# A change to a kernel

A Trainium2 kernel in raw Bass. Each change is traced through the code before it is run; then its result is given, and at the end why.

## The inputs

From the reference program:

~~~python
D_MODEL = 2048
BATCH = 1
SEQ = 256
DEPTH = 1
DA_HEADS = 4
DA_HD = 64
DA_W = DA_HEADS * 2 * DA_HD
SW_HEADS = 8
SW_KV = 2
SW_HD = 64
WINDOW = 128
SW_QW = SW_HEADS * SW_HD
SW_KW = SW_KV * SW_HD
MB_HEADS = 8
MB_HD = 64
MB_W = MB_HEADS * MB_HD
MB_BLOCK = 256
MB_TOPK = 3
MB_CHUNK = 32
Q_BLOCK = 128
N_BUCKETS = 32
MAX_DIST = 128
N_ATT_HEADS = DA_HEADS + SW_HEADS + MB_HEADS
N_BRANCH = 3
IN_W = 3 * DA_W + SW_QW + 2 * SW_KW + 3 * MB_W + N_BRANCH * D_MODEL
D_FF = 5632
CONV_W = 3
EPS = 1e-6
DEPTH_2 = 2
N_MIXERS = 2
GRID_W = 64
N_META = 16
NORM_EPS = 1e-6
ATTN_HEADS = 16
ATTN_KV_HEADS = 8
ATTN_GROUP = ATTN_HEADS // ATTN_KV_HEADS
ATTN_HEAD_DIM = 128
ATTN_WIDTH = ATTN_HEADS * ATTN_HEAD_DIM
ATTN_KV_WIDTH = ATTN_KV_HEADS * ATTN_HEAD_DIM
ATTN_IN = 2 * ATTN_WIDTH + 2 * ATTN_KV_WIDTH
ROPE_THETA = 10000.0
ROPE_AXIS_DIM = ATTN_HEAD_DIM // 2
GLA_HEADS = 4
GLA_KEY_DIM = D_MODEL // 2
GLA_VALUE_DIM = D_MODEL
GLA_HEAD_K = GLA_KEY_DIM // GLA_HEADS
def setup_inputs(seed=0):
    out = dict(first_inputs(seed))
    for name, value in second_inputs(seed + 1).items():
        if name != "x":
            out[name + "_2"] = value
    return out
def setup_inputs(seed=0):
    import zlib
    import numpy as np
    out = dict(_drawn_inputs(seed))
    spreads = {}
    factors = {'sinks': 4.641,
     'post_ffn_g': 3.465,
     'post_norm_2': 3.469,
     'attn_q_norm_2': 8.0,
     'attn_k_norm_2': 8.0,
     'gla_gk_bias_2': 2.671,
     'gla_o_norm_2': 6.124}
    for name, (base, spread) in spreads.items():
        noise = np.random.default_rng([zlib.crc32(name.encode()), seed]).standard_normal(out[name].shape)
        drawn = base * np.exp(spread * noise) if base else spread * noise
        out[name] = __import__('jax').numpy.asarray(drawn.astype(out[name].dtype))
    for name, factor in factors.items():
        out[name] = (out[name] * factor).astype(out[name].dtype)
    return out
~~~

## The kernel

This version passes the check below. Parts that the changes do not touch are left out, as marked.

~~~python
import math
from contextlib import ExitStack
import numpy as np
import concourse.bass as bass
from concourse import mybir
F32 = mybir.dt.float32
F32R = mybir.dt.float32r
ALU = mybir.AluOpType
ACT = mybir.ActivationFunctionType
AX = mybir.AxisListType
P = 128
D = 2048
# ... lines 13 to 15 left out
T2 = TB + TM
AS = 320
EPS = 1e-6
# ... lines 19 to 21 left out
N_BUCKETS, MAX_DIST = 32, 128
# ... lines 23 to 25 left out
FT = D_FF // P
# ... lines 27 to 31 left out
GL_HEADS, GL_K, GL_V, GL_RANK, GL_CHUNK = 4, 256, 512, 16, 64
GL_NORMALIZER = 16.0
KT = 8
UNIT = 1024
RAW, RING, LEAD = 8, 4, 3
# ... lines 37 to 41 left out
TRIPS, UNITS, CHUNKS, U0, C0 = {}, {}, {}, {}, {}
_u = _c = 0
for _name, _trips, _units, _chunks in STREAM:
    TRIPS[_name], UNITS[_name], CHUNKS[_name], U0[_name], C0[_name] = _trips, _units, _chunks, _u, _c
# ... lines 46 to 51 left out
PAR = {}
# ... lines 53 to 68 left out
    half = N_BUCKETS // 2
# ... lines 70 to 93 left out
def two_blocks_kernel(nc, A, out):
    ctx = ExitStack()
    with ctx:
        place_at = [(nc.sbuf_base + 31) // 32 * 32]
        def sb(name, shape, dt=F32, at_=None):
            size = int(np.prod(shape[1:])) * 4
            off = place_at[0] if at_ is None else at_
            t = nc.alloc_sbuf_tensor_at(name, shape, dt, offset=off)
            if at_ is None:
                place_at[0] = off + (size + 31) // 32 * 32
            return t
        def sem(name):
            return ctx.enter_context(nc.semaphore(name))
# ... lines 107 to 114 left out
        xstat = sb("xstat", [P, 4, 2])
# ... lines 116 to 124 left out
        xtok = sb("xtok", [P, 2, D], at_=cum_at)
# ... lines 126 to 128 left out
        tmp_at = place_at[0]
        tmp = sb("tmp", [P, 4, T2])
        probT_more = sb("probT_more", [P, 2, 384], at_=tmp_at)
# ... lines 132 to 137 stand in the diff
            off, made = R2 if base is None else base, []
            for name, shape, dt in parts:
                made.append(sb(name, shape, dt, at_=off))
# ... lines 141 to 169 left out
        XN_AT = [R2, R2 + 4 * 3 * D, R2 + 4 * (24 * T2 + 3 * 1024), R2 + 4 * (16 * T2 + 3 * D)]
# ... lines 171 to 174 left out
        xnorm = [xn] + [sb(f"xn{b}", [P, 2, D], at_=XN_AT[b]) for b in (1, 2, 3)]
        (yT,) = region(("yT", [P, KD, T2], F32))
# ... lines 177 to 189 left out
        (gqk, v3, v3m, gg, maskf, maskb, reset, vt3, qdec, kinv, kendf, kendb, kfar, kback, sc, osq3, scm) = region(
            ("gqk", [P, 16, T2], F32), ("v3", [P, 2, D], F32), ("v3m", [P, D], F32R), ("gg", [P, KD, TB], F32), ("maskf", [P, P], F32),
            ("maskb", [P, P], F32), ("reset", [P, T2], F32), ("vt3", [P, 2, 4, T2], F32), ("qdec", [P, 2, 2, TB], F32),
            ("kinv", [P, 2, 2, TB], F32), ("kendf", [P, 2, T2], F32), ("kendb", [P, 2, TB], F32), ("kfar", [P, 2, 240], F32),
            ("kback", [P, 2, 192], F32), ("sc", [P, 2, TB], F32), ("osq3", [P, 4, TB], F32), ("scm", [P, TB], F32R))
# ... lines 195 to 198 left out
        up_w = sb("up_w", [2 * GL_RANK, 2, KT * P], F32, at_=up_at)
# ... lines 200 to 209 left out
        bank = ctx.enter_context(nc.psum_tensor("bank", [P, 8, 512], F32))
# ... lines 211 to 273 left out
        whi_ready, wlo_ready, tile_pass, acc_free = map(sem, "whi_ready wlo_ready tile_pass acc_free".split())
# ... lines 275 to 277 left out
        xn_ready, xn_turned, par_turned, par_ready, meta_taken = map(
# ... lines 279 to 288 left out
        s_ready, s_biased, max_ready, max_sink, p_ready, sink_ready, sum_sink, inv_sum, p_second, p_scaled, \
            p_turned, pT_ready, o_ready, o_free, yhi_ready, a_summed, a_root, a_rstd, \
            a_normed, ya_hi, y_done = map(
                sem, "s_ready s_biased max_ready max_sink p_ready sink_ready sum_sink inv_sum p_second p_scaled "
                     "p_turned pT_ready o_ready o_free yhi_ready a_summed a_root a_rstd "
                     "a_normed ya_hi y_done".split())
        mix_two, mix_hi, mix_sum = map(sem, "mix_two mix_hi mix_sum".split())
# ... lines 296 to 309 stand in the diff
                     "o3_ready o3_sq o3_sum o3_root o3_rstd o3_scaled z3_ready z3hi".split())
        gain_in, out_made, stored = map(sem, "gain_in out_made stored".split())
# ... lines 312 to 315 left out
            lo_tiles += tiles
# ... lines 317 to 327 stand in the diff
            if b == 2:
                return yn2[:, c0 // P:(c0 + n) // P, tt * P:(tt + 1) * P]
            return (yn1 if b == 1 else yn3)[:, tt, c0:c0 + n].rearrange("p (k f) -> p k f", f=P)
        def gain_rows(b, c0, n):
# ... lines 332 to 337 stand in the diff
            return 2 * (c % 2) + tt + (4 if b == 3 else 0)
# ... lines 339 to 475 left out
        def _(act):
            def split(u, i=0, n=0):
                if not under(u, i, n, N_UNITS) and isinstance(i, int):
                    return
# ... lines 480 to 491 stand in the diff
                        read_out(i, chunk, U0[ph] + j, n)
                    if after:
                        after(i, j)
            def stream(ph, read_out, split_before=0):
                first = 1 if split_before else 0
                if split_before:
                    trip(ph, 0, read_out, split_before=split_before)
                if TRIPS[ph] <= 2:
                    for i in range(first, TRIPS[ph]):
                        trip(ph, i, read_out)
                else:
                    with act.Fori(first, TRIPS[ph]) as i:
                        trip(ph, i, read_out)
            def passed(u, tile, i, n):
                act.wait_ge(tile_pass, at(4 * u + tile, i, 4 * n))
            def tiles_to(dst_of, func=ACT.Copy, T=TB):
                def read_out(i, chunk, u, n):
# ... lines 509 to 537 left out
            def start_step(i, j):
# ... lines 539 to 550 left out
                if j == 8:
                    act.wait_ge(par_turned, PAR_GROUPS + 1)
# ... lines 553 to 560 stand in the diff
                        passed(u, 2 * tt + 2, i, n)
                        rows_squared(b, 2 * i + chunk, tt)
                return read_out
            def y_mean(b, tt):
                act.wait_ge(y_sum, 2 * (b - 1) + tt + 1)
                act.activation(xstat[:, 0, tt:tt + 1], xstat[:, 0, tt:tt + 1], ACT.Sqrt, bias=eps, scale=1.0 / D).then_inc(y_root, 1)
            def x_square(b, tt, half):
                c0 = half * (D // 2)
                act.wait_ge(x_updated, x_updates(b, tt, c0 + D // 2))
                act.activation(xnorm[b][:, tt, c0:c0 + D // 2], xtok[:, tt, c0:c0 + D // 2], ACT.Square,
                               accum_out=xstat[:, 2 + tt, half:half + 1]).then_inc(xs_squared, 1)
            def x_mean(b, tt):
                act.wait_ge(xs_sum, 2 * (b - 1) + tt + 1)
                act.activation(xstat[:, 1, tt:tt + 1], xstat[:, 1, tt:tt + 1], ACT.Sqrt, bias=eps, scale=1.0 / D)\
                   .then_inc(xs_root, 1)
            def norm_hi(b, g):
                act.wait_ge(xn_turned, KD // 2 * b + g + 1)
                for k in (2 * g, 2 * g + 1):
                    act.activation(ha(ahi, k, 0, TB), turned(k), ACT.Identity, scale=par[:, G_PRE[b] + k:G_PRE[b] + k + 1])\
                       .then_inc(hhi_ready, 1)
# ... lines 581 to 588 left out
            def beside_up(i, j):
# ... lines 590 to 593 left out
                if j == 1:
                    x_square(1, 0, 0)
                    x_square(1, 1, 0)
                if j in (2, 3):
                    x_square(1, j - 2, 1)
# ... lines 599 to 617 stand in the diff
                if n == 1:
                    act.wait_ge(acc_free, 4 * (C0["aout"] + 4))
                if n == 2:
                    act.wait_ge(m_made, 2)
                act.activation(sqm[:, :, :], src, ACT.Square).then_inc(m_root, 1)
# ... lines 623 to 630 left out
            def branch_step(m):
                if m < 24:
# ... lines 633 to 638 left out
                    for q, (c0, c1) in enumerate(((0, P), (P, 384))):
                        act.activation(prob[:, m % 4, c0:c1], sbias[:, m % 2, c0:c1], ACT.Exp, bias=nmax[:, m, q:q + 1],
                                       accum_out=ssum[:, m, q:q + 1]).then_inc(p_ready, 1)
# ... lines 642 to 658 left out
                def after(i, j):
                    m = step_beside(ph, i, j)
                    if m is not None:
                        branch_step(m)
                    if ph == "gates" and i == 1:
                        branch_norm(j)
                return after
            def branch_norm(j):
                if j == 3:
                    act.wait_ge(o_free, DA_HEADS)
                    act.activation(osq[:, :, :], osb[:, :, :], ACT.Square).then_inc(a_root, 1)
                    for c in range(2):
                        act.wait_ge(a_summed, c + 1)
                        act.activation(ors[:, 2 * c:2 * c + 2, :], bank[:, 4 + c, :].rearrange("p (h t) -> p h t", h=2), ACT.Sqrt,
                                       bias=eps, scale=1.0 / P).then_inc(a_root, 1)
# ... lines 674 to 701 left out
            def gates_out(i, chunk, u, n):
                for t in range(4):
                    passed(u, t + 1, i, n)
                    act.activation(gate[:, bass.ds(i * 4 + t, 1), :], bank[:, t:t + 1, 0:TB], ACT.Sigmoid,
                                   bias=par[:, bass.ds(i * 4 + (PAR["b_gate"] + t), 1)]).then_inc(acc_free, 1)
# ... lines 707 to 736 left out
            def up_out(i, chunk, u, n):
                if isinstance(i, int) and chunk == 0:
                    rows_spread()
                for t in range(4):
                    r = (t % 2) + (t // 2) * FT + 2 * chunk
                    act.wait_ge(up_scaled, at(4 * chunk + t + 1, i, 8))
                    act.activation(cv[:, t, :], bank[:, 4 * chunk + t, 0:TB], ACT.Identity,
                                   bias=par[:, bass.ds(i * 4 + (PAR["conv_b"] + r), 1)],
                                   scale=par[:, bass.ds(i * 4 + (PAR["conv_w"] + 2 * 2 * FT + r), 1)]).then_inc(tap2, 1)
                for t in range(2):
                    act.wait_ge(acc_free, at(4 * (C0["up"] + chunk) + t + 1, i, 8))
                    act.activation(cv[:, t, :], cv[:, t, :], ACT.Gelu_apprx_tanh).then_inc(gelu_done, 1)
            trip("up", 0, up_out, after=beside_up)
            with act.Fori(1, TRIPS["up"]) as i:
                trip("up", i, up_out)
# ... lines 752 to 759 stand in the diff
                        passed(u, t + 1, i, n)
                        act.activation(dst[:, bass.ds(i * 4 + t, 1), 0:T], bank[:, t:t + 1, 0:T], func, scale=scale)\
                           .then_inc(acc_free, 1)
                return read_out
            def qk_norm(i, j):
                p, late = divmod(j, 2)
                if not late:
# ... lines 767 to 769 left out
                    act.activation(sq2[:, p % 2:p % 2 + 1, :], qk2[:, bass.ds(i * 4 + (p - 4), 1), :], ACT.Square)\
                       .then_inc(qk_sq, 1)
            def qk_late(i, j):
                p, late = divmod(j, 2)
                if not late:
                    act.wait_ge(qk_sum, at(p - 3, i, 4))
                    act.activation(rs2[:, p % 2, :], bank[:, 4 + p % 2, 0:T2], ACT.Sqrt, bias=eps, scale=1.0 / AT_HD)\
                       .then_inc(qk_root, 1)
            qk_out = feature_out(qk2, T2, ACT.Copy)
            def beside_first_qk(i, j):
                if j < 4:
# ... lines 781 to 787 stand in the diff
                trip("aqk", i, qk_out, qk_norm, qk_late)
            def values(s):
                for n, step in enumerate(VALUE_STEPS):
# ... lines 791 to 799 left out
            def attend(s):
                h, second = divmod(s, 2)
                for q in parts_of(s):
                    rows = parts_rows(q)
# ... lines 804 to 806 left out
                    act.activation(probs(h, q), bank[0:rows, (4, 5, 4)[q], 0:T2], ACT.Exp,
                                   bias=nm2[0:rows, h, q:q + 1], accum_out=sum2[0:rows, h, q:q + 1]).then_inc(p2_ready, 1)
# ... lines 809 to 835 left out
            def before_aout(i, j):
                if (i, j) == (0, 0):
                    act.wait_ge(tile_pass, 4 * U0["aout"])
                    for h in range(FIRST_GATED, 8):
                        gated_hi(h)
            def beside_aout(i, j):
# ... lines 842 to 844 left out
                if (i, j) == (0, 2):
                    load_gain(3, A["post_norm_2"], 0, gain_rows(3, 0, D))
# ... lines 847 to 856 stand in the diff
                if j == 1:
# ... lines 858 to 864 left out
            q_out = feature_out(gqk, TB, ACT.Copy, GL_K ** -0.5)
# ... lines 866 to 881 stand in the diff
            for i in range(2, TRIPS["gqk"]):
                trip("gqk", i, feature_out(gqk, T2, ACT.Copy), after=up_high)
            def lr_out(i, chunk, u, n):
                passed(u, 4, i, n)
                act.activation(lrT[0:R, :], bank[0:R, 0, 0:T2], ACT.Copy)
                act.activation(lrT[R:2 * R, :], bank[0:R, 0, 0:T2], ACT.Copy).then_inc(up_hi, 1)
            stream("lr", lr_out)
            def log_decay(g, j):
                a = zabs[:, g % 2, :, :]
                if j == 0:
                    for t in range(4):
# ... lines 893 to 896 left out
                        act.activation(zabs[:, g % 2, t, :], bank[:, 4 + t, 0:T2], ACT.Abs,
                                       bias=par[:, PAR["gla_gk_bias_2"] + n:PAR["gla_gk_bias_2"] + n + 1]).then_inc(z_abs, 1)
# ... lines 899 to 975 left out
            def rows_out(i, chunk, u, n):
                for tt in range(2):
                    passed(u, 2 * tt + 2, i, n)
                    c = 2 * i + chunk
                    act.activation(orow[:, tt, 512 * c:512 * c + 512], bank[:, 2 * chunk + tt, :], ACT.Square,
                                   accum_out=ysum[:, tt, c:c + 1]).then_inc(y_squared, 1)
# ... lines 982 to 986 left out
        def _(dve):
            def split(u, i=0, n=0):
                if not under(u, i, n, N_UNITS) and isinstance(i, int):
                    return
                dve.wait_ge(whi_ready, at(u + 1, i, n))
# ... lines 992 to 1003 stand in the diff
                        read_out(i, chunk, U0[ph] + j, n)
                    if after:
                        after(i, j)
            def stream(ph, read_out=None, split_before=0):
                first = 1 if split_before else 0
                if split_before:
                    trip(ph, 0, read_out, split_before=split_before)
                if TRIPS[ph] <= 2:
                    for i in range(first, TRIPS[ph]):
                        trip(ph, i, read_out)
                else:
                    with dve.Fori(first, TRIPS[ph]) as i:
                        trip(ph, i, read_out)
# ... lines 1017 to 1043 left out
            def start_step(i, j):
# ... lines 1045 to 1054 left out
                if j == 8:
# ... lines 1056 to 1063 left out
                    dve.wait_ge(lam_ready, 4)
                    dve.tensor_scalar(lam[:, 3:4], lam[:, 2:3], -LAM_INIT, None, ALU.add).then_inc(lam_ready, 1)
# ... lines 1066 to 1072 stand in the diff
                    y.then_inc(y_gained, 1)
                else:
                    y.then_inc(acc_free, 2)
            def y_summed(b, tt):
                dve.wait_ge(y_squared, 8 * (b - 1) + 6 + tt + 1)
                dve.tensor_reduce(xstat[:, 0, tt:tt + 1], ynsum[:, tt, :], AX.X, ALU.add).then_inc(y_sum, 1)
            def y_inverse(b, tt):
                n = 2 * (b - 1) + tt + 1
# ... lines 1081 to 1097 stand in the diff
                n = 2 * b + tt + 1
                dve.wait_ge(xs_root, n)
                dve.reciprocal(xstat[:, 1, tt:tt + 1], xstat[:, 1, tt:tt + 1]).then_inc(xs_rstd, 1)
                dve.wait_ge(xs_rstd, n)
                dve.tensor_scalar(rxdiag[:, tt * P:(tt + 1) * P], ident[:, :], xstat[:, 1, tt:tt + 1], None, ALU.mult)\
# ... lines 1103 to 1116 left out
            def beside_up(i, j):
# ... lines 1118 to 1124 left out
                if j == 4:
                    for tt in range(2):
                        x_summed(1, tt)
                if j == 5:
                    for tt in range(2):
                        x_inverse(1, tt)
# ... lines 1131 to 1143 stand in the diff
                dve.wait_ge(hhi_ready, KD * b + 2 * g + 2)
# ... lines 1145 to 1172 stand in the diff
                        for tt in range(2):
                            rows_gained(b, 2 * i + chunk, tt)
                return read_out
            def meta_sum(n):
                dve.wait_ge(m_root, 2 * n + 1)
                dve.tensor_reduce(mstat[:, 0, :], sqm[:, :, :].rearrange("p k t -> p t k"), AX.X, ALU.add).then_inc(m_rstd, 1)
# ... lines 1179 to 1254 left out
                def after(i, j):
                    m = step_beside(ph, i, j)
                    if m is not None:
                        branch_step(m)
                    if ph == "gates" and i == 1:
                        branch_norm(j)
# ... lines 1261 to 1306 left out
            def up_out(i, chunk, u, n):
                if isinstance(i, int) and chunk == 0:
                    dve.wait_ge(rx_row, 1)
                for t in range(4):
                    dve.wait_ge(tile_pass, at(4 * u + 2 * t - 2, i, 4 * n))
                    rows = bank[:, 4 * chunk + t, 0:TB]
                    dve.tensor_tensor(rows, rows, rxrow[:, 0:TB], ALU.mult).then_inc(up_scaled, 1)
                for t in range(4):
                    r = (t % 2) + (t // 2) * FT + 2 * chunk
                    for back in (1, 2):
                        dve.wait_ge((tap2, tap1)[back - 1], at(4 * chunk + t + 1, i, 8))
                        tap = par[:, bass.ds(i * 4 + (PAR["conv_w"] + (2 - back) * 2 * FT + r), 1)]
                        dve.scalar_tensor_tensor(cv[:, t, back:TB], bank[:, 4 * chunk + t, 0:TB - back], tap,
                                                 cv[:, t, back:TB], ALU.mult, ALU.add).then_inc((tap1, acc_free)[back - 1], 1)
                for t in range(2):
                    dve.wait_ge(gelu_done, at(2 * chunk + t + 1, i, 4))
                    dve.wait_ge(acc_free, at(4 * (C0["up"] + chunk) + t + 3, i, 8))
                    dve.wait_ge(act_ready, at(LO["ff"] + 2 * chunk, i, 4))
                    dve.tensor_tensor(pr[:, t, :], cv[:, t, :], cv[:, 2 + t, :], ALU.mult).then_inc(ff_prod, 1)
# ... lines 1326 to 1333 stand in the diff
                    if not under(p - 5, i, 4, 0):
                        qk_rotate(p - 1, i)
                    return
                dve.wait_ge(qk_root, at(p - 3, i, 4))
                dve.reciprocal(rs2[:, p % 2, :], rs2[:, p % 2, :]).then_inc(qk_rstd, 1)
# ... lines 1339 to 1357 left out
            def attend(s):
                h, second = divmod(s, 2)
                for q in parts_of(s):
                    rows = parts_rows(q)
# ... lines 1362 to 1392 left out
                                      v2m[0:TM, i * 512:(i + 1) * 512].bitcast(F32), ALU.subtract).then_inc(v_low, 1)
# ... lines 1394 to 1400 stand in the diff
            trip("av", 0, after=lambda i, j: qk_norm(TRIPS["aqk"], j))
# ... lines 1402 to 1418 left out
            def before_aout(i, j):
# ... lines 1420 to 1422 left out
            def beside_aout(i, j):
                if i == 0 and j < 2:
                    for h in range(8 + 4 * j, 12 + 4 * j):
                        gated_low(h)
# ... lines 1427 to 1435 stand in the diff
                if j == 2:
                    meta_inverse(1)
                    y = yT[:, :, TB:T2]
# ... lines 1439 to 1459 left out
            def lr_out(i, chunk, u, n):
                dve.wait_ge(up_hi, 2)
                dve.tensor_tensor(lrT[2 * R:3 * R, :], bank[0:R, 0, 0:T2], lrT[0:R, :].bitcast(F32), ALU.subtract)\
                   .then_inc(acc_free, 4)
            stream("lr", lr_out)
# ... lines 1465 to 1471 stand in the diff
                        dve.wait_ge(z_abs, n + 1)
                        dve.tensor_scalar(cum[:, n, :], bank[:, 4 + t, 0:T2], column("gla_gk_bias_2", n), 0.0, ALU.add,
                                          ALU.min).then_inc(z_min, 1)
                if j == 3:
                    dve.wait_ge(z_ln, g + 1)
# ... lines 1477 to 1524 left out
            def blocks(ap, p0, p1, c0, step, width):
                rows = ap[p0:p1, :]
# ... lines 1527 to 1610 left out
        def _(pe):
# ... lines 1612 to 1708 left out
            def rows_of_unit(ph, b, i, j):
# ... lines 1710 to 1714 left out
                for tt in range(2):
# ... lines 1716 to 1719 left out
                    for k in range(nk):
                        if c == 0 and tt == 0:
                            pe.wait_ge(act_ready, LO[("mix", "ff")[b - 1]] + k0 + k + 1)
                        for wp, ap in PASSES:
                            tokens_of = ha(src[ap], k0 + k, tt * P, P) if b == 1 else src[ap][:, k0 + k, tt * P:(tt + 1) * P]
                            mm = pe.matmul(bank[:, row_bank(b, c, tt), :], tokens_of, w[wp][:, k, :],
                                           start=begins and k == 0 and (wp, ap) == (0, 0),
                                           stop=ends and k == nk - 1 and wp == 1)
                    mm.then_inc(tile_pass, 2)
            def norm_turn(b, g):
# ... lines 1730 to 1736 stand in the diff
            def keep_busy(b, n):
                for _ in range(n):
# ... lines 1739 to 1745 stand in the diff
                pe.matmul(bank[:, 4, 0:TM], ones[:, :], mstat[:, 0, :], start=True, stop=True).then_inc(m_mean, 1)
            def branch_step(m):
                read = {0: ("qkva", 2), 4: ("qkva", 3), 8: ("kvb", 1), 16: ("qkvc", 2), 20: ("qkvc", 3)}.get(m)
                if read:
                    pe.wait_ge(acc_free, 4 * (C0[read[0]] + read[1]))
# ... lines 1751 to 1888 left out
            TOK = ((0, P), (P, P), (TB, TM))
# ... lines 1890 to 1959 left out
            def aqk_trip(i, norms=True):
                for j in range(UNITS["aqk"]):
# ... lines 1962 to 1969 stand in the diff
                aqk_trip(i)
            for i in range(TRIPS["av"]):
                for j in range(UNITS["av"]):
# ... lines 1973 to 1998 left out
            norm(3)
            def beside_gqk(j):
                if j in (1, 3):
# ... lines 2002 to 2009 stand in the diff
            pe.wait_ge(m_ready, 2)
            with pe.Fori(2, TRIPS["gqk"]) as i:
                for j in range(UNITS["gqk"]):
                    features("gqk", i, j, model(T2), T2)
# ... lines 2014 to 2139 left out
        def _(pool):
# ... lines 2141 to 2144 left out
            with pool.Fori(0, TRIPS["up"]) as i:
                for t in range(4):
                    pool.wait_ge(ff_prod, at(t + 1, i, 4))
# ... lines 2148 to 2154 stand in the diff
                pool.wait_ge(qk_normed, n + 1)
                if n >= 2:
                    pool.wait_ge(qk_done, n - 1)
                pool.tensor_tensor(nc2[:, n % 2, :], n2[:, n % 2, :], cos[:, :], ALU.mult).then_inc(qk_cos, 1)
# ... lines 2159 to 2200 left out
~~~

## The check

Each version is built for the chip and then run in the instruction-level simulator with its race detector on. The run must end, and the outputs must be finite and agree with the reference within bounds. A version can fail by a data race, a semaphore race, a deadlock, NaN or inf, wrong values, a read of memory that it has not written, or a refusal by the build. The simulator fills memory that was never written with NaN and refuses most reads of bytes that still belong to an earlier tile. The race detector takes semaphore waits and drains, with what follows from them, as order. Queue order serves between TensorE's matmuls and transposes, except in the row-tile case below; on another engine it does not order a compute instruction's write after an earlier compute instruction's read, whatever the distance. It also counts as data races, when nothing orders them, two engines on one PSUM bank and 32-partition quadrant, reads included; two matmuls from different row tiles of one tiling mode into one bank and quadrant; and two Pool instructions in which different Q7 cores both read or both write the same 16 partitions, the cores being counted from each operand's start partition. A wait on an engine's compute instruction covers its earlier compute instructions. Most reads of SBUF or PSUM bytes last written under another tensor's name are refused, padding included.

## Change 1, to the kernel above

~~~diff
--- before.py
+++ after.py
@@ -132,6 +132,8 @@
         sqm = sb("sqm", [P, KD, TM], at_=tmp_at)
         hm = sb("hm", [P, KD, TM], at_=tmp_at + KD * TM * 4)
         mstat = sb("mstat", [P, 2, TM], at_=tmp_at + 2 * KD * TM * 4)
+        xpart = sb("xpart", [P, 2, 3, 4], at_=tmp_at + 3 * T2 * 4)
+        xterm = sb("xterm", [P, 2, 3], at_=tmp_at + 3 * T2 * 4 + 96)
         R2 = place_at[0] + (128 - place_at[0]) % 256
         LIMIT = nc.sbuf_usable_end
         def region(*parts, base=None):
@@ -296,14 +298,15 @@
         rx_diag, rx_spread, rx_row, up_scaled = map(sem, "rx_diag rx_spread rx_row up_scaled".split())
         tap2, tap1, gelu_done, ff_prod, ffhi_ready = map(
             sem, "tap2 tap1 gelu_done ff_prod ffhi_ready".split())
-        rope_in, qk_sq, qk_sum, qk_root, qk_rstd, qk_normed, qk_cos, qk_sin, qk_done = map(
-            sem, "rope_in qk_sq qk_sum qk_root qk_rstd qk_normed qk_cos qk_sin qk_done".split())
+        const_in, x_terms = sem("const_in"), sem("x_terms")
+        qk_sq, qk_sum, qk_root, qk_rstd, qk_normed, qk_cos, qk_sin, qk_done = map(
+            sem, "qk_sq qk_sum qk_root qk_rstd qk_normed qk_cos qk_sin qk_done".split())
         qk_turned = [sem("qk_turned0"), sem("qk_turned1")]
         s2_ready, max2_ready, p2_ready, inv2, p2_scaled, p2_turned, pT2_act, pT2_dve, o2_ready, o2_taken, z2_ready, v2_turned, v2_taken, \
             z2hi = map(sem, "s2_ready max2_ready p2_ready inv2 p2_scaled p2_turned pT2_act pT2_dve o2_ready o2_taken "
                             "z2_ready v2_turned v2_taken z2hi".split())
-        x_parked, x_back, up_clear, gla_const, z_sum, z_abs, z_min, z_exp, z_ln, z_sub, cum_ready, v3_turned, v3_taken = map(
-            sem, "x_parked x_back up_clear gla_const z_sum z_abs z_min z_exp z_ln z_sub cum_ready v3_turned v3_taken".split())
+        x_parked, x_back, up_clear, z_sum, z_abs, z_min, z_exp, z_ln, z_sub, cum_ready, v3_turned, v3_taken = map(
+            sem, "x_parked x_back up_clear z_sum z_abs z_min z_exp z_ln z_sub cum_ready v3_turned v3_taken".split())
         e_q, e_k, e_d, e_dec, d_sub, q_dec, k_inv, k_end, k_far, sc_sum, x_sum, xm_sum, sc_part, sc_own, sc_ready, scm_ready, \
             o3_ready, o3_sq, o3_sum, o3_root, o3_rstd, o3_scaled, z3_ready, z3hi = map(
                 sem, "e_q e_k e_d e_dec d_sub q_dec k_inv k_end k_far sc_sum x_sum xm_sum sc_part sc_own sc_ready scm_ready "
@@ -317,11 +320,12 @@
         G_PRE = [PAR["pre_mix_g"], PAR["pre_ffn_g"], PAR["pre_norm_2"], PAR["pre_norm_2"] + KD]
         G_POST_META = PAR["post_norm_2"]
         OUT_STREAM = [None, "wout", "down", "aout"]
-        XN_PIECES = ((0, 0, D), (1, 0, 512), (1, 512, 1024), (1, 1024, D))
-        N_XN = [0, None, 3, 7]
+        N_XN = [0, None, 3, 11]
         X_PIECES = [None] + [((0, 0, 512), (1, 0, 512), (0, 512, 1024), (1, 512, 1024), (0, 1024, D), (1, 1024, D))] \
-            + [((0, 0, 1024), (0, 1024, D), (1, 0, 1024), (1, 1024, D))] * 2
-        N_XU = [None, 0, 6, 10]
+            + [tuple((tt, 512 * c, 512 * c + 512) for c in (3, 0, 1, 2) for tt in range(2))] * 2
+        N_XU = [None, 0, 6, 14]
+        N_XS = [None, 2, 6, 20]
+        N_XT = [None, None, 0, 14]
         def x_updates(b, tt, c1):
             return N_XU[b] + max(n + 1 for n, (row, _, end) in enumerate(X_PIECES[b]) if row == tt and end <= c1)
         def y_rows(b, tt, c0, n):
@@ -332,6 +336,13 @@
             if b == 2:
                 return gain2[:, c0 // P:(c0 + n) // P, 0:P]
             return (gain1 if b == 1 else gain3)[:, c0:c0 + n].rearrange("p (k f) -> p k f", f=P)
+        def squares_to(b, tt, c):
+            if b == 1 or c < 3:
+                return y_rows(b, tt, 512 * c, 512)
+            return spare_rows(b, tt)
+        def spare_rows(b, n):
+            rows = bank[:, 4 + n, :] if b == 2 else xnorm[3][:, n // 2, 512 * (n % 2):512 * (n % 2) + 512]
+            return rows.rearrange("p (k f) -> p k f", f=P)
         def x_rows(tt, c0, n):
             return xtok[:, tt, c0:c0 + n].rearrange("p (k f) -> p k f", f=P)
         def row_bank(b, c, tt):
@@ -480,12 +491,12 @@
                 ring_waits(act, None, i, u, n, landed=True)
                 c = unit_width(u, i, n)
                 act.activation(whi[:, u % RING, 0:c], raw[:, u % RAW, 0:c], ACT.Copy).then_inc(whi_ready, 1)
-            def trip(ph, i, read_out, before=None, after=None, split_before=0):
+            def trip(ph, i, read_out, before=None, after=None, split_before=0, held=0):
                 n = UNITS[ph]
                 for j in range(n):
                     if before:
                         before(i, j)
-                    if j >= split_before:
+                    if split_before <= j < n - held:
                         split(U0[ph] + j + LEAD, i, n)
                     chunk, _, ends = chunk_of(ph, j)
                     if ends and read_out:
@@ -553,8 +564,19 @@
                     act.activation(xm[:, :, :], bank[:, 4, 0:KD * TM].rearrange("p (k t) -> p k t", k=KD), ACT.Copy)\
                        .then_inc(meta_taken, 1)
             def rows_squared(b, c, tt):
-                act.activation(y_rows(b, tt, 512 * c, 512), bank[:, row_bank(b, c, tt), :].rearrange("p (k f) -> p k f", f=P),
+                if b > 1 and c == 3:
+                    act.wait_ge(xs_squared, N_XS[b] + 12)
+                act.activation(squares_to(b, tt, c), bank[:, row_bank(b, c, tt), :].rearrange("p (k f) -> p k f", f=P),
                                ACT.Square, accum_out=ynsum[:, tt, c:c + 1]).then_inc(y_squared, 1)
+            def rows_moments(b, c):
+                for tt in range(2):
+                    if b == 3:
+                        act.wait_ge(y_gained, 2 * c + tt + 1)
+                    else:
+                        act.wait_ge(acc_free, 4 * (C0[OUT_STREAM[b]] + c) + 2 * tt + 2)
+                    for q, rows in ((0, x_rows(tt, 512 * c, 512)), (2, y_rows(b, tt, 512 * c, 512))):
+                        act.wait_ge(xs_squared, N_XS[b] + 4 * c + 2 * tt + q // 2)
+                        act.activation(spare_rows(b, 0), rows, ACT.Square, accum_out=xpart[:, tt, q, c:c + 1]).then_inc(xs_squared, 1)
             def rows_out_of(b):
                 def read_out(i, chunk, u, n):
                     for tt in range(2):
@@ -599,19 +621,42 @@
                 if j == 4:
                     x_mean(1, 0)
                     x_mean(1, 1)
-            def norm(b):
+            def tail_squared(b, tt):
+                act.wait_ge(x_updated, N_XU[b] + tt + 1)
+                act.wait_ge(y_squared, 8 * b)
+                act.activation(spare_rows(b, tt), x_rows(tt, 1536, 512), ACT.Square, accum_out=xstat[:, 2 + tt, 0:1])\
+                   .then_inc(xs_squared, 1)
+            def tail_mean(b, tt):
+                act.wait_ge(xs_sum, 2 * (b - 1) + tt + 1)
+                act.wait_ge(xs_squared, N_XS[b] + 12 + tt + 1)
+                act.activation(xstat[:, 1, tt:tt + 1], xstat[:, 2 + tt, 0:1], ACT.Sqrt, bias=xterm[:, tt, 2:3], scale=1.0 / D)\
+                   .then_inc(xs_root, 1)
+            def x_normed(b, piece):
+                tt, c0, c1 = X_PIECES[b][piece]
+                act.wait_ge(xs_rstd, 2 * b + tt + 1)
+                act.wait_ge(x_updated, N_XU[b] + piece + 1)
+                act.activation(xnorm[b][:, tt, c0:c1], xtok[:, tt, c0:c1], ACT.Copy, scale=xstat[:, 1, tt:tt + 1]).then_inc(xn_ready, 1)
+            def norm(b, ph):
                 y_mean(b, 0)
-                x_square(b, 0, 0)
                 y_mean(b, 1)
-                x_square(b, 0, 1)
-                x_square(b, 1, 0)
-                x_mean(b, 0)
-                x_square(b, 1, 1)
-                x_mean(b, 1)
-                for g in range(4):
-                    norm_hi(b, g)
+                tail_squared(b, 0)
+                tail_squared(b, 1)
+                tail_mean(b, 0)
+                tail_mean(b, 1)
+                x_normed(b, 2)
+                norm_hi(b, 0)
+                norm_hi(b, 1)
+                x_normed(b, 4)
+                x_normed(b, 5)
+                split(U0[ph] + LEAD - 1)
             def later_hi(b):
-                return lambda i, j: norm_hi(b, 4 + j) if j < 4 else None
+                def after(i, j):
+                    if j < 2:
+                        for tt in range(2):
+                            x_normed(b, (6, 0)[j] + tt)
+                    if j < 6:
+                        norm_hi(b, 2 + j)
+                return after
             def meta_square(n, src):
                 if n == 0:
                     act.wait_ge(meta_taken, 1)
@@ -752,8 +797,10 @@
             act.wait_ge(tile_pass, 4 * U0["down"])
             load_gain(2, A["post_ffn_g"], 0, gain_rows(2, 0, D))
             load_roots(2)
-            stream("down", rows_out_of(2))
-            norm(2)
+            down_rows = rows_out_of(2)
+            trip("down", 0, down_rows, after=lambda i, j: rows_moments(2, 0) if j == 28 else None)
+            trip("down", 1, down_rows, after=lambda i, j: rows_moments(2, j // 24 + 1) if j in (4, 28) else None, held=1)
+            norm(2, "aqk")
             def feature_out(dst, T, func, scale=1.0):
                 def read_out(i, chunk, u, n):
                     for t in range(4):
@@ -781,7 +828,7 @@
                     norm_hi(2, 4 + j)
                 if j == 4:
                     for t, name in ((cos, "c_cos"), (sin, "c_sin")):
-                        act.dma_start(t[:, :], A[name]).then_inc(rope_in, 16)
+                        act.dma_start(t[:, :], A[name]).then_inc(const_in, 16)
             trip("aqk", 0, qk_out, after=beside_first_qk)
             trip("aqk", 1, qk_out, qk_norm, qk_late)
             with act.Fori(2, TRIPS["aqk"]) as i:
@@ -847,10 +894,12 @@
                     load_roots(3)
                 if i and j == 2:
                     turned_squares(i - 1)
+                if i and j == 5:
+                    rows_moments(3, i - 1)
             for i in range(TRIPS["aout"]):
-                trip("aout", i, feature_out(yT, T2, ACT.Copy), before_aout, beside_aout)
+                trip("aout", i, feature_out(yT, T2, ACT.Copy), before_aout, beside_aout, held=int(i == TRIPS["aout"] - 1))
             turned_squares(3)
-            norm(3)
+            norm(3, "gqk")
             def beside_gqk(i, j):
                 if j == 0:
                     meta_square(1, yT[:, :, TB:T2])
@@ -866,16 +915,16 @@
             trip("gqk", 0, q_out, after=later_hi(3))
             gain_all = bass.AP(tensor=A["post_norm_2"].tensor, offset=D, ap=[[0, P], [1, D]])
             for t, name in ((maskf, "c_mask_f"), (maskb, "c_mask_b"), (reset, "c_reset")):
-                act.dma_start(t[:, :], A[name]).then_inc(gla_const, 16)
+                act.dma_start(t[:, :], A[name]).then_inc(const_in, 16)
             act.wait_ge(up_clear, 2)
             for d in range(2):
-                act.dma_start(up_w[d * GL_RANK:(d + 1) * GL_RANK, d, :], A["gla_gk_up_2"][0, d]).then_inc(gla_const, 16)
+                act.dma_start(up_w[d * GL_RANK:(d + 1) * GL_RANK, d, :], A["gla_gk_up_2"][0, d]).then_inc(const_in, 16)
             act.dma_start(park_dram, xtok[:, :, :].rearrange("p t n -> p (t n)")).then_inc(x_parked, 16)
             trip("gqk", 1, q_out, after=beside_gqk)
             R = 2 * GL_RANK
             def up_high(i, j):
                 if (i, j) == (2, 0):
-                    act.wait_ge(gla_const, 80)
+                    act.wait_ge(const_in, 112)
                     act.activation(up_parts[0:R, :, :], up_w[:, :, :], ACT.Copy)
                 if (i, j) == (2, 3):
                     act.activation(up_parts[2 * R:3 * R, :, :], up_w[:, :, :], ACT.Copy).then_inc(up_hi, 1)
@@ -992,12 +1041,12 @@
                 c = unit_width(u, i, n)
                 dve.tensor_tensor(wlo[:, u % RING, 0:c], raw[:, u % RAW, 0:c], whi[:, u % RING, 0:c].bitcast(F32),
                                   ALU.subtract).then_inc(wlo_ready, 1)
-            def trip(ph, i, read_out=None, before=None, after=None, split_before=0):
+            def trip(ph, i, read_out=None, before=None, after=None, split_before=0, held=0):
                 n = UNITS[ph]
                 for j in range(n):
                     if before:
                         before(i, j)
-                    if j >= split_before:
+                    if split_before <= j < n - held:
                         split(U0[ph] + j + LEAD, i, n)
                     chunk, _, ends = chunk_of(ph, j)
                     if ends and read_out:
@@ -1066,7 +1115,12 @@
             def rows_gained(b, c, tt):
                 if c == 0 and tt == 0:
                     dve.wait_ge(row_gain, 16 * b)
-                dve.wait_ge(y_squared, 8 * (b - 1) + 2 * c + tt + 1)
+                if b == 1 or c < 3:
+                    dve.wait_ge(y_squared, 8 * (b - 1) + 2 * c + tt + 1)
+                elif b == 2:
+                    dve.wait_ge(tile_pass, 4 * (U0["down"] + 2 * UNITS["down"] - 1) + 2 * tt + 2)
+                else:
+                    dve.wait_ge(y_turned, 2 * c + tt + 1)
                 y = dve.tensor_tensor(y_rows(b, tt, 512 * c, 512), bank[:, row_bank(b, c, tt), :].rearrange("p (k f) -> p k f", f=P),
                                       gain_rows(b, 512 * c, 512), ALU.mult)
                 if b == 3:
@@ -1081,17 +1135,37 @@
                 dve.wait_ge(y_root, n)
                 dve.reciprocal(xstat[:, 0, tt:tt + 1], xstat[:, 0, tt:tt + 1]).then_inc(y_rstd, 1)
                 dve.wait_ge(y_rstd, n)
-            def x_update(b, tt, half):
-                c0, n = half * (D // 2), D // 2
+            def row_made(b, c, tt):
                 if b == 3:
-                    dve.wait_ge(y_gained, 6 + tt + 1)
+                    dve.wait_ge(y_gained, 2 * c + tt + 1)
                 else:
-                    dve.wait_ge(acc_free, 4 * (C0[OUT_STREAM[b]] + 3) + 2 * tt + 2)
-                dve.scalar_tensor_tensor(x_rows(tt, c0, n), y_rows(b, tt, c0, n), xstat[:, 0, tt:tt + 1], x_rows(tt, c0, n),
-                                         ALU.mult, ALU.add).then_inc(x_updated, 1)
+                    dve.wait_ge(acc_free, 4 * (C0[OUT_STREAM[b]] + c) + 2 * tt + 2)
+            def rows_crossed(b, c):
+                for tt in range(2):
+                    row_made(b, c, tt)
+                    if b == 3 or c or tt:
+                        dve.wait_ge(x_terms, N_XT[b] + 2 * c + tt)
+                    dve.scalar_tensor_tensor(spare_rows(b, 2), y_rows(b, tt, 512 * c, 512), 1.0, x_rows(tt, 512 * c, 512),
+                                             ALU.mult, ALU.mult, accum_out=xpart[:, tt, 1, c:c + 1]).then_inc(x_terms, 1)
+            def row_coefficients(b):
+                dve.wait_ge(xs_squared, N_XS[b] + 12)
+                dve.wait_ge(x_terms, N_XT[b] + 6)
+                dve.tensor_reduce(xpart[:, :, :, 3], xpart[:, :, :, 0:3], AX.X, ALU.add).then_inc(x_terms, 1)
+                dve.wait_ge(x_terms, N_XT[b] + 7)
+                for q, (by, more) in enumerate(((1.0 / D, EPS), (2.0 / D, 0.0), (1.0 / D, 0.0))):
+                    dve.tensor_scalar(xpart[:, :, q, 3], xpart[:, :, q, 3], by, more, ALU.mult, ALU.add).then_inc(x_terms, 1)
+            def row_terms(b, tt):
+                n = N_XT[b] + 10 + 2 * tt
+                r, own = xstat[:, 0, tt:tt + 1], xpart[:, tt, :, 3:4]
+                dve.wait_ge(x_terms, n)
+                dve.scalar_tensor_tensor(xterm[:, tt, 0:1], own[:, 2, :], r, own[:, 1, :], ALU.mult, ALU.add).then_inc(x_terms, 1)
+                dve.wait_ge(x_terms, n + 1)
+                dve.scalar_tensor_tensor(xterm[:, tt, 1:2], xterm[:, tt, 0:1], r, own[:, 0, :], ALU.mult, ALU.add).then_inc(x_terms, 1)
+                dve.wait_ge(x_terms, n + 2)
+                dve.tensor_scalar(xterm[:, tt, 2:3], xterm[:, tt, 1:2], EPS, None, ALU.max).then_inc(xs_sum, 1)
             def x_piece(b, piece):
                 tt, c0, c1 = X_PIECES[b][piece]
-                dve.wait_ge(acc_free, 4 * (C0[OUT_STREAM[b]] + (c1 - 1) // 512) + 2 * tt + 2)
+                row_made(b, (c1 - 1) // 512, tt)
                 dve.scalar_tensor_tensor(x_rows(tt, c0, c1 - c0), y_rows(b, tt, c0, c1 - c0), xstat[:, 0, tt:tt + 1],
                                          x_rows(tt, c0, c1 - c0), ALU.mult, ALU.add).then_inc(x_updated, 1)
             def x_inverse(b, tt):
@@ -1131,13 +1205,13 @@
             def x_summed(b, tt):
                 dve.wait_ge(xs_squared, 2 + 4 * (b - 1) + (4 if b == 1 else 2 * tt + 2))
                 dve.tensor_reduce(xstat[:, 1, tt:tt + 1], xstat[:, 2 + tt, :], AX.X, ALU.add).then_inc(xs_sum, 1)
+            def x_scale(b, tt):
+                dve.wait_ge(xs_root, 2 * b + tt + 1)
+                dve.reciprocal(xstat[:, 1, tt:tt + 1], xstat[:, 1, tt:tt + 1]).then_inc(xs_rstd, 1)
             def x_normed(b, piece):
-                tt, c0, c1 = XN_PIECES[piece]
-                if c0 == 0:
-                    n = 2 * b + tt + 1
-                    dve.wait_ge(xs_root, n)
-                    dve.reciprocal(xstat[:, 1, tt:tt + 1], xstat[:, 1, tt:tt + 1]).then_inc(xs_rstd, 1)
-                    dve.wait_ge(xs_rstd, n)
+                tt, c0, c1 = X_PIECES[b][piece]
+                dve.wait_ge(xs_rstd, 2 * b + tt + 1)
+                dve.wait_ge(x_updated, N_XU[b] + piece + 1)
                 dve.tensor_scalar(xnorm[b][:, tt, c0:c1], xtok[:, tt, c0:c1], xstat[:, 1, tt:tt + 1], None, ALU.mult)\
                    .then_inc(xn_ready, 1)
             def norm_lo(b, g):
@@ -1145,28 +1219,31 @@
                 for k in (2 * g, 2 * g + 1):
                     dve.scalar_tensor_tensor(ha(alo, k, 0, TB), turned(k), par[:, G_PRE[b] + k:G_PRE[b] + k + 1],
                                              ha(ahi, k, 0, TB).bitcast(F32), ALU.mult, ALU.subtract).then_inc(act_ready, 1)
-            def norm(b):
+            def norm(b, ph):
                 rows_gained(b, 3, 0)
                 y_summed(b, 0)
+                rows_gained(b, 3, 1)
                 y_inverse(b, 0)
-                x_update(b, 0, 0)
-                rows_gained(b, 3, 1)
                 y_summed(b, 1)
-                x_update(b, 0, 1)
+                x_piece(b, 0)
                 y_inverse(b, 1)
-                x_update(b, 1, 0)
-                x_summed(b, 0)
-                x_update(b, 1, 1)
-                x_normed(b, 0)
-                x_summed(b, 1)
-                x_normed(b, 1)
-                x_normed(b, 2)
-                for g in range(4):
-                    if g == 2:
-                        x_normed(b, 3)
-                    norm_lo(b, g)
+                x_piece(b, 1)
+                row_terms(b, 0)
+                row_terms(b, 1)
+                x_piece(b, 2)
+                x_scale(b, 0)
+                x_piece(b, 3)
+                x_scale(b, 1)
+                x_normed(b, 3)
+                x_piece(b, 4)
+                x_piece(b, 5)
+                norm_lo(b, 0)
+                norm_lo(b, 1)
+                split(U0[ph] + LEAD - 1)
+                x_piece(b, 6)
+                x_piece(b, 7)
             def later_lo(b):
-                return lambda i, j: norm_lo(b, 4 + j) if j < 4 else None
+                return lambda i, j: norm_lo(b, 2 + j) if j < 6 else None
             def rows_out_of(b):
                 def read_out(i, chunk, u, n):
                     if 2 * i + chunk < 3:
@@ -1326,8 +1403,16 @@
             trip("up", 0, up_out, after=beside_up)
             with dve.Fori(1, TRIPS["up"]) as i:
                 trip("up", i, up_out)
-            stream("down", rows_out_of(2))
-            norm(2)
+            down_rows = rows_out_of(2)
+            def beside_down(i, j):
+                c = 2 * i + j // 24 - 1
+                if j % 24 == 2 and 0 <= c < 3:
+                    rows_crossed(2, c)
+                if (i, j) == (1, 36):
+                    row_coefficients(2)
+            trip("down", 0, down_rows, after=beside_down)
+            trip("down", 1, down_rows, after=beside_down, held=1)
+            norm(2, "aqk")
             def qk_norm(i, j):
                 p, odd = divmod(j, 2)
                 if odd:
@@ -1394,7 +1479,7 @@
                 if second and s >= 17:
                     gated((s - 17) // 2)
             trip("aqk", 0, after=later_lo(2))
-            dve.wait_ge(rope_in, 32)
+            dve.wait_ge(const_in, 32)
             trip("aqk", 1, after=qk_norm)
             with dve.Fori(2, TRIPS["aqk"]) as i:
                 trip("aqk", i, after=qk_norm)
@@ -1427,9 +1512,13 @@
                 if i and j == 3:
                     for tt in range(2):
                         rows_gained(3, i - 1, tt)
+                if i and j == 4:
+                    rows_crossed(3, i - 1)
+                if i == TRIPS["aout"] - 1 and j == 6:
+                    row_coefficients(3)
             for i in range(TRIPS["aout"]):
-                trip("aout", i, None, before_aout, beside_aout)
-            norm(3)
+                trip("aout", i, None, before_aout, beside_aout, held=int(i == TRIPS["aout"] - 1))
+            norm(3, "gqk")
             def beside_gqk(i, j):
                 if j == 0:
                     meta_sum(1)
@@ -1465,7 +1554,7 @@
             def log_decay(g, j):
                 if g == 0 and j == 0:
                     dve.wait_ge(x_parked, 16)
-                    dve.wait_ge(gla_const, 80)
+                    dve.wait_ge(const_in, 112)
                 if j == 0:
                     for t in range(4):
                         n = 4 * g + t
@@ -1730,7 +1819,7 @@
                 if b == 1:
                     pe.wait_ge(x_updated, N_XU[b] + (2 if g < 2 else 4 if g < 4 else 6))
                 else:
-                    pe.wait_ge(xn_ready, N_XN[b] + (2 if g < 2 else 3 if g < 4 else 4))
+                    pe.wait_ge(xn_ready, N_XN[b] + 2 * (g // 2 + 1))
                 if g >= 4:
                     pe.wait_ge(act_ready, LO[f"norm{b}"] + 2 * (g - 4) + 2)
                 turn_rows(xtok if b == 1 else xnorm[b], g).then_inc(xn_turned, 1)
@@ -1739,7 +1828,7 @@
                     pe.matmul(bank[:, 0 if b == 3 else 7, 0:P], ones[:, :], ident[:, :], start=True, stop=True)
             def norm(b):
                 keep_busy(b, 46 if b == 2 else 36)
-                for g in range(4):
+                for g in range(2):
                     norm_turn(b, g)
             def meta_mean(n):
                 pe.wait_ge(m_rstd, 2 * n + 1)
@@ -1962,8 +2051,8 @@
                     features("aqk", i, j, model(T2), T2, None if norms else LO["norm2"])
                     if norms:
                         qk_norm(i, j)
-                    elif j < 4:
-                        norm_turn(2, 4 + j)
+                    elif j < 6:
+                        norm_turn(2, 2 + j)
             aqk_trip(0, norms=False)
             aqk_trip(1)
             with pe.Fori(2, TRIPS["aqk"]) as i:
@@ -2002,8 +2091,8 @@
                     meta_mean((j + 1) // 2)
             for j in range(UNITS["gqk"]):
                 features("gqk", 0, j, model(TB), TB, LO["norm3"])
-                if j < 4:
-                    norm_turn(3, 4 + j)
+                if j < 6:
+                    norm_turn(3, 2 + j)
             for j in range(UNITS["gqk"]):
                 features("gqk", 1, j, model(TB), TB)
                 beside_gqk(j)
@@ -2148,7 +2237,7 @@
                     pool.tensor_copy(ghi[:, bass.ds(i * 4 + t, 1), :], pr[:, t % 2:t % 2 + 1, :]).then_inc(ffhi_ready, 1)
                     pool.wait_ge(ffhi_ready, at(t + 1, i, 4))
                     low(glo[:, bass.ds(i * 4 + t, 1), :], pr[:, t % 2:t % 2 + 1, :], ghi[:, bass.ds(i * 4 + t, 1), :], act_ready)
-            pool.wait_ge(rope_in, 32)
+            pool.wait_ge(const_in, 32)
             pool.memset(v2m[0:64 + TM, :].bitcast(F32), 0.0)
             pool.memset(pT3[0:64 + TM, :, :].bitcast(F32), 0.0).then_inc(up_clear, 1)
             for n in range(24):
~~~

### Trace

1. The hunks, in order.
- Adds `xpart` (96 B) and `xterm` (24 B) over `tmp`.
- Merges `rope_in` and `gla_const` into `const_in`; adds `x_terms`.
- New piece tables: `N_XN`, `X_PIECES`, `N_XU`, `N_XS`, `N_XT`.
- Adds `squares_to` and `spare_rows` (banks 4 to 6, or xnorm[3]).
- `held` added to both `trip`s.
- ACT: `rows_squared`, `rows_moments`, `tail_squared`, `tail_mean`, `x_normed`, `norm`, `later_hi`; "down" written as two `trip` calls; moments beside "aout".
- DVE: `rows_gained` waits changed; `row_made`, `rows_crossed`, `row_coefficients`, `row_terms`, `x_scale`, new `norm`, `beside_down`.
- PE: `norm_turn` count, two groups in `norm`, six beside the first trip.
- Pool: `const_in` wait.

2. Space. T2 = 256 + 16 = 272, so `tmp` holds 4352 B. `xpart` covers bytes 3264 to 3360 and `xterm` 3360 to 3384. `probT_more` ends at 3072 and `mstat` at 2176, so neither overlaps. Each `xpart` slot 0 to 2 is written by an accumulator before `tensor_reduce` reads it, slot 3 is written by the reduce, and `xterm` is written before it is read. Uses of `tmp` on left-out lines cannot be traced.

3. `const_in`. Rope brings 32, then five DMAs bring 80, so 112. Can DVE's or Pool's wait for 32 be met by a mask DMA? Those are issued after "gqk" trip 0 on ACT, which comes after the attention that uses `qk_done`, itself made after both waits. The counts agree.

4. `xs_squared`. `N_XS[2]` = 2 + 4 = 6. Moments give 3 chunks × 2 rows × 2 = 12 and tails give 2, so 20 = `N_XS[3]`. The wait `N_XS[b] + 4 * c + 2 * tt + q // 2` gives 6, 7, 8, 9 for c = 0, so the scratch writes to `spare_rows(b, 0)` are serialised.

5. `x_terms`. Crossed 6, reduce 1, coefficients 3, row terms 4: 14 = `N_XT[3]`. `row_terms(b, 0)` waits for 10, 11, 12 and `row_terms(b, 1)` for 12, 13, 14. `xs_sum` has 2 from b = 1, then waits of 3 and 4. These close.

6. `xn_ready`, raised by ACT and DVE. For b = 2 the base is 3. PE waits 5 for groups 0 and 1; pieces 2 (ACT) and 3 (DVE) are the only increments, since ACT's piece 4 follows `norm_hi(b, 1)`, which waits for PE's second turn. Pieces 4, 5, then 6, 7, then 0, 1 come from ACT for waits 7, 9 and 11. Eight in all: 11 = `N_XN[3]`. No wait can be met by a wrong increment.

7. `held` split. Trip "down" 1 omits the split at its last j; it is the unit `U0["aqk"] + LEAD - 1`, issued inside `norm`. PE's `norm` turns need only pieces 2 and 3, so no cycle appears. In trip 0, `norm_turn(2, 2 + j)` follows unit j; group 2 is available to both engines before unit 2 needs it.

8. "down" timing. 48 units a trip, chunks ending at j = 23 and 47. ACT moments at (0,28), (1,4) and (1,28) take c = 0, 1, 2; DVE crosses at (0,26), (1,2) and (1,26). All come after the chunk ends. `row_coefficients` at (1,36) waits for 6 + 12 = 18, reached by ACT's (1,28) work. In these steps ACT writes bank 4 and DVE bank 6, while `row_bank` gives 0 to 3 for b = 2. These banks are distinct.

9. Chunk 3 of "down" (i = 1, chunk = 1, last unit u). ACT, through `rows_out_of(2)`, does `passed(u, 2 * tt + 2, i, n)` and then `rows_squared(2, 3, tt)`, which reads `bank[:, row_bank(b, c, tt), :]`. `row_bank(2, 3, tt)` = 2 × 1 + tt: bank 2 for tt = 0 and bank 3 for tt = 1. Its output moved to bank 4 or 5, so the old overwrite of `y_rows` by both engines is gone.

10. DVE, in `norm(2)`, runs `rows_gained(b, 3, 0)`. Earlier it had `dve.wait_ge(y_squared, 8 * (b - 1) + 2 * c + tt + 1)`, that is 15 for tt = 0, which made it follow ACT's square. Now `elif b == 2` waits only `tile_pass` at `4 * (U0["down"] + 2 * UNITS["down"] - 1) + 2 * tt + 2`. That is 4u + 2 for tt = 0, exactly the value ACT waits for. It then reads `bank[:, row_bank(b, c, tt), :]`: bank 2, all 128 partitions.

11. Does anything else order the two reads of bank 2? ACT's extra wait is `xs_squared` ≥ 18, its own moments, done around (1,28). DVE's `row_gain` wait applies to c = 0 only. `y_summed(b, 0)` does wait for `y_squared`, but stands after the gained instruction. ACT waits on nothing raised by `rows_gained(2, 3, 0)` before its square. So neither read precedes the other through any semaphore. For tt = 1, `rows_gained(b, 3, 1)` follows `y_summed(b, 0)`, which waits for `y_squared` ≥ 15, covering ACT's tt = 0 square only; bank 3 is also read by both with no order for tt = 1.

12. Is a pair of reads harmless? The Trainium skill's PSUM page says that ScalarE reading and VectorE reading one bank and quadrant raise `PSUM_COLLISION`, reads against reads included, and the check counts reads too. Both instructions start on the same `tile_pass` value, so on the chip they would overlap as well.

13. b = 3. Here `dve.wait_ge(y_turned, 2 * c + tt + 1)` replaces `y_squared`. The reader on ACT is `turned_squares`, and its lines and the banks' numbers in full are partly left out; the same pairing on banks 6 and 7 is likely but is not needed.

14. Remaining places. ACT's tail for b = 3 writes xnorm[3] row 0 columns 0 to 1023; `x_normed(3, 4)` overwrites columns 512 to 1023 after `norm_hi`, which follows PE's wait on DVE's piece 3, itself behind `xs_rstd` for tt = 1 and both tail squares. That is ordered. Operand forms such as `scalar_tensor_tensor` with `accum_out`, and its reduction, are not settled by the printed lines.

15. Weighing. No count, cycle or space fault appears on the printed lines. The unordered ScalarE and VectorE reads of banks 2 and 3 at the end of "down" hold on every schedule, because the removed `y_squared` wait was the sole order. The forecast is a data race reported as a PSUM bank conflict.

Verdict before the run: it fails with a data race (chance of passing: 5 in 100).

### Result

The version failed with a data race.

~~~text
PsumBankConflict: PSUM bank conflict (core 0): DVE READ(bank) and the earlier Activation READ(bank) both use PSUM bank 2, partitions 0-31, and nothing orders them: the earlier instruction is Activation instruction #887 and engine DVE is only synchronized with Activation instructions through #886.
Prior Instruction I-3285 : ACT Activation wait:S[xs_squared]>=18 out=[dt.float32@bank_set+2048:[[4096, 128], [1, 512]], dt.float32@ynsum_54_set+3:[[8, 128], [1, 1]]] in=[dt.float32@bank_set+1024:[[4096, 128], [1, 512]], 0, 1, 0] func=ActivationFunctionType.Square  update:S[y_squared]++1
Current Instruction I-6433 : DVE TensorTensor out=[dt.float32@yn2_112_set+3840:[[5120, 128], [320, 4], [1, 128]]] in=[dt.float32@bank_set+1024:[[4096, 128], [1, 512]], dt.float32@gain2_113_set+3840:[[5120, 128], [320, 4], [1, 128]]] op=AluOpType.mult  update:S[acc_free]+=2
~~~

## Trying a fix

Steps 10 and 11 already hold this fault: instruction #887 is the ACT square of chunk 3 in bank 2, and I-6433 is `rows_gained(2, 3, 0)`. A repair must put `y_squared` back before every chunk's product, b = 3 included. Printed lines also show a stall: `beside_first_qk` still calls `norm_hi(2, 4 + j)`, never `later_hi(2)`.

~~~diff
--- before.py
+++ after.py
@@ -825,7 +825,6 @@
             qk_out = feature_out(qk2, T2, ACT.Copy)
             def beside_first_qk(i, j):
-                if j < 4:
-                    norm_hi(2, 4 + j)
-                if j == 4:
+                later_hi(2)(i, j)
+                if j == 6:
                     for t, name in ((cos, "c_cos"), (sin, "c_sin")):
                         act.dma_start(t[:, :], A[name]).then_inc(const_in, 16)
@@ -1116,10 +1115,5 @@
                 if c == 0 and tt == 0:
                     dve.wait_ge(row_gain, 16 * b)
-                if b == 1 or c < 3:
-                    dve.wait_ge(y_squared, 8 * (b - 1) + 2 * c + tt + 1)
-                elif b == 2:
-                    dve.wait_ge(tile_pass, 4 * (U0["down"] + 2 * UNITS["down"] - 1) + 2 * tt + 2)
-                else:
-                    dve.wait_ge(y_turned, 2 * c + tt + 1)
+                dve.wait_ge(y_squared, 8 * (b - 1) + 2 * c + tt + 1)
                 y = dve.tensor_tensor(y_rows(b, tt, 512 * c, 512), bank[:, row_bank(b, c, tt), :].rearrange("p (k f) -> p k f", f=P),
                                       gain_rows(b, 512 * c, 512), ALU.mult)
~~~

ACT's chunk 3 squares wait only for `tile_pass` and their own moments, so waits for 15 and 16 order both banks without a cycle; b = 3 likely matches. `later_hi(2)` supplies pieces 6, 7, 0, 1 and groups 2 to 7, which PE needs. Issuing the rope DMAs at j = 6 keeps them, and Pool's memsets behind `const_in`, after group 7. Left-out overlaps in `tmp` and in the R2 regions, and the bounds, remain the risk. Chance of passing: 72 in 100.

The patched version passed the check.

The run confirms that the two edits together pass; the patched version was not run on a chip. The restored wait cures the unordered reads and gives up only the overlap of DVE's chunk 3 product with ACT's square. The try's "A repair must put `y_squared` back before every chunk's product, b = 3 included" says too much: chunks 0 to 2 had kept that wait, only chunk 3 of b = 2 and b = 3 had lost it, and the need for it at b = 3 rests on left-out lines of `turned_squares`. `later_hi(2)` supplies the missing pieces and groups. No run tested that hunk alone, nor the move to j = 6, which is not proven needed: it guards against overlaps in R2 that are a guess at left-out lines.

## Why change 1 failed

The deciding rule is that two engines may not use one PSUM bank and quadrant unordered, reads included; the check and the Trainium skill's PSUM page state it. Before the change, the `y_squared` wait made each product follow ACT's square. Both reads now start from one semaphore value, so a chip is likely to be harmed as well.

The second fault, read from the code and not shown by a run alone, has its own rule: a wait for at least a count is met only if enough increments to reach it are still issued, by whichever engine. `beside_first_qk` kept the old groups while `norm` shrank to two, so groups 2 and 3 and pieces 6, 7, 0 and 1 had no issuer on ACT.

The trace in hindsight. The forecast of a data race was right; steps 10 and 11 decided it.

Step 6 is false: "Pieces 4, 5, then 6, 7, then 0, 1 come from ACT" and "Eight in all". For b = 2 ACT never runs `later_hi(2)`. Only pieces 2 to 5 arrive, so `xn_ready` stops at 3 + 4 = 7 while PE's group 4 needs 9.

Step 7's "group 2 is available to both engines before unit 2 needs it" is false: ACT never runs `norm_hi(2, 2)`, so `hhi_ready` stays at 36 while `norm_lo(2, 2)` needs 38. Step 15's "No count, cycle or space fault appears on the printed lines" therefore fails: a deadlock stood behind the race (not run alone).

Step 11's bank 3 follows from the printed waits in the same way. Step 13's banks 6 and 7 stay likely, since the wait in `turned_squares` is left out; the patched version restores the `y_squared` wait for all of them. Step 8's unit counts also lean on left-out lines.

To carry over. When a change replaces a consumer's wait on another engine's read of a PSUM bank with a wait on the matmul, check whether anything still orders the two reads. When a split of work between `norm` and a first trip moves, check every caller, unchanged callbacks included.
